# A change to a kernel

A Trainium2 kernel in Tile. Each change is traced through the code before it is run; then its result is given, and at the end why.

## The inputs

From the reference program:

~~~python
D_MODEL = 1024
BATCH = 1
SEQ = 1024
DEPTH = 1
CHUNK = 64
D_SSM = D_MODEL // 2
SSM_GROUP = 16
N_GROUPS = D_SSM // SSM_GROUP
STATE = 64
N_HEADS = 8
HEAD_DIM = 64
D_ATTN = N_HEADS * HEAD_DIM
D_IN = D_SSM + 3 * D_ATTN
D_FF = 4 * D_MODEL
Q_BLOCK = 128
EPS = 1e-6
DT_MIN = 1e-3
DT_MAX = 1e-1
kernel_name = "hybrid_s5_stickbreaking_gated_block"
_drawn_inputs = setup_inputs
def setup_inputs(seed: int = 0) -> dict:
    key = jax.random.key(seed)
    ks = jax.random.split(key, 22)
    f32 = jnp.float32
    def nrm(k, shape, scale):
        return jax.random.normal(k, shape, f32) * scale
    x = nrm(ks[0], (BATCH, SEQ, D_MODEL), 1.0)
    norm_mix = 1.0 + nrm(ks[1], (DEPTH, D_MODEL), 0.02)
    w_in = nrm(ks[2], (DEPTH, D_MODEL, D_IN), D_MODEL ** -0.5)
    A_re = -0.5 + nrm(ks[3], (DEPTH, N_GROUPS, STATE), 0.01)
    A_im = jnp.pi * jnp.arange(STATE, dtype=f32) + nrm(ks[4], (DEPTH, N_GROUPS, STATE), 0.01)
    log_dt = jax.random.uniform(ks[5], (DEPTH, N_GROUPS), f32, math.log(DT_MIN), math.log(DT_MAX))
    B_re = nrm(ks[6], (DEPTH, N_GROUPS, STATE, SSM_GROUP), (2 * SSM_GROUP) ** -0.5)
    B_im = nrm(ks[7], (DEPTH, N_GROUPS, STATE, SSM_GROUP), (2 * SSM_GROUP) ** -0.5)
    C_re = nrm(ks[8], (DEPTH, N_GROUPS, SSM_GROUP, STATE), STATE ** -0.5)
    C_im = nrm(ks[9], (DEPTH, N_GROUPS, SSM_GROUP, STATE), STATE ** -0.5)
    D_skip = nrm(ks[10], (DEPTH, D_SSM), 1.0)
    w_glu = nrm(ks[11], (DEPTH, D_SSM, D_SSM), D_SSM ** -0.5)
    b_glu = nrm(ks[12], (DEPTH, D_SSM), 0.02)
    w_up_ssm = nrm(ks[13], (DEPTH, D_SSM, D_MODEL), D_SSM ** -0.5)
    w_up_attn = nrm(ks[14], (DEPTH, D_ATTN, D_MODEL), D_ATTN ** -0.5)
    w_gate = nrm(ks[15], (DEPTH, D_MODEL, 2 * D_MODEL), D_MODEL ** -0.5)
    b_gate = nrm(ks[16], (DEPTH, 2 * D_MODEL), 0.02)
    w_out = nrm(ks[17], (DEPTH, D_MODEL, D_MODEL), D_MODEL ** -0.5)
    norm_mlp = 1.0 + nrm(ks[18], (DEPTH, D_MODEL), 0.02)
    w_ff1 = nrm(ks[19], (DEPTH, D_MODEL, D_FF), D_MODEL ** -0.5)
    w_ff2 = nrm(ks[20], (DEPTH, D_FF, D_MODEL), D_FF ** -0.5)
    norm_final = 1.0 + nrm(ks[21], (D_MODEL,), 0.02)
    return {"x": x, "norm_mix": norm_mix, "w_in": w_in, "A_re": A_re, "A_im": A_im,
            "log_dt": log_dt, "B_re": B_re, "B_im": B_im, "C_re": C_re, "C_im": C_im,
            "D_skip": D_skip, "w_glu": w_glu, "b_glu": b_glu, "w_up_ssm": w_up_ssm,
            "w_up_attn": w_up_attn, "w_gate": w_gate, "b_gate": b_gate, "w_out": w_out,
            "norm_mlp": norm_mlp, "w_ff1": w_ff1, "w_ff2": w_ff2, "norm_final": norm_final}
def setup_inputs(seed=0):
    import zlib
    import numpy as np
    out = dict(_drawn_inputs(seed))
    spreads = {}
    factors = {'norm_mix': 5.266,
     'A_re': 200.0,
     'A_im': 79.128,
     'log_dt': 81.368,
     'B_re': 157.36,
     'B_im': 155.744,
     'C_re': 155.568,
     'C_im': 160.472,
     'b_glu': 29.336,
     'b_gate': 8.0,
     'norm_mlp': 3.335,
     'norm_final': 21.186}
    for name, (base, spread) in spreads.items():
        noise = np.random.default_rng([zlib.crc32(name.encode()), seed]).standard_normal(out[name].shape)
        drawn = base * np.exp(spread * noise) if base else spread * noise
        out[name] = __import__('jax').numpy.asarray(drawn.astype(out[name].dtype))
    for name, factor in factors.items():
        out[name] = (out[name] * factor).astype(out[name].dtype)
    return out
~~~

## The kernel

This version passes the check below. Parts that the changes do not touch are left out, as marked.

~~~python
import math
from contextlib import ExitStack
import concourse.bass as bass
import concourse.tile as tile
from concourse import mybir
from concourse._compat import with_exitstack
F32 = mybir.dt.float32
F32R = mybir.dt.float32r
BF16 = mybir.dt.bfloat16
I32 = mybir.dt.int32
AF = mybir.ActivationFunctionType
ALU = mybir.AluOpType
PSUM = bass.MemoryType.PSUM
P = 128
T = 1024
D = 1024
KB = D // P
TB = T // P
NH = 8
GP = 16
L = 8
EPS = 1e-6
MASKED = -1.0e30
MAGIC = 12582912.0
GATES = list(range(16))
PLAIN = 1
BEFORE_Y = 18
SUMS_EACH = 3
BESIDE_Y = 4
LOADS = [(2, 3), (6, 0)]
ONACT = ()
TLO = (0, 1, 2, 3)
TTAG = ("raw", "q", "raw", "q")
ADDG = (1,)
SUMG = (3, 5, 6, 7)
SQA = (0, 2, 3, 4, 6)
LOV = (3,)
BETWEEN = ["", "", "", "", "0", "1", "2", "3"]
WOV = ()
WOR = ["raw", "raw", "raw", "q", "raw", "q", "raw", "q"]
WOA = (0, 1)
WOAT = (5, 6)
MGG = ()
LAGS = (6, 7)
SLOTS = {"raw": 2, "w": 6, "q": 3, "h": 8, "a": 24, "e": 6, "t": 2}
BANKS = {"mm": 2, "z": 3, "tr": 2, "av": 1}
@with_exitstack
def layer_kernel(ctx: ExitStack, tc: tile.TileContext, a, out):
    nc = tc.nc
    V, G, S, PE = nc.vector, nc.gpsimd, nc.scalar, nc.tensor
    cp = ctx.enter_context(tc.tile_pool(name="const", bufs=1))
    sb = ctx.enter_context(tc.tile_pool(name="slots", bufs=1))
    pp = ctx.enter_context(tc.tile_pool(name="psum", bufs=1, space=PSUM))
    dp = ctx.enter_context(tc.tile_pool(name="dram", bufs=1, space=bass.MemoryType.DRAM))
    count = [0]
    def stored(x, queue):
        count[0] += 1
        d = dp.tile([P, 1024], F32, tag=f"dram{count[0]}", name=f"dram{count[0]}")
        queue.dma_start(d, x)
        return d
    def load(src, tag):
        x = slot(tag)
        nc.sync.dma_start(x, src)
        return x
    def slot(tag, dtype=F32, cols=1024):
        count[0] += 1
        return sb.tile([P, cols], dtype, tag=tag, bufs=SLOTS[tag], name=f"{tag}{count[0]}")
    def bank(tag, dtype=F32):
        count[0] += 1
        return pp.tile([P, 512], dtype, tag=tag, bufs=BANKS[tag], name=f"{tag}{count[0]}")
    def f32(x):
        return x.bitcast(F32)
    iext = cp.tile([P, 15, 16], F32, name="iext")
    G.memset(iext, 0.0)
    G.affine_select(out=iext[:, 0:8, :].rearrange("p a b -> p (a b)"),
                    in_=iext[:, 0:8, :].rearrange("p a b -> p (a b)"),
                    compare_op=ALU.not_equal, fill=1.0, base=0, pattern=[[-1, P]], channel_multiplier=1)
    iflat = iext.rearrange("p a b -> p (a b)")
    ident = iflat[:, 0:P]
    identb = cp.tile([P, P], BF16, name="identb")
    V.tensor_copy(identb, ident)
    maskb = cp.tile([P, P], BF16, name="maskb")
    G.memset(maskb, 0.0)
    G.affine_select(out=maskb, in_=maskb, compare_op=ALU.is_gt, fill=MASKED, base=0, pattern=[[-1, P]],
                    channel_multiplier=1)
    vec = cp.tile([P, 36], F32, name="vec")
    ones = cp.tile([P, 1], F32, name="ones")
    V.memset(ones, 1.0)
    S.activation(ones, ones, AF.Sqrt)
    def load_w(src, tag="w"):
        return split_w(load(src, "raw"), tag)
    def split_w(raw, tag="w"):
        hi, lo = slot(tag, F32R), slot(tag, F32R)
        S.activation(hi, raw, AF.Copy)
        G.tensor_tensor(lo, raw, f32(hi), op=ALU.subtract)
        return hi, lo
    def ts(o, x, s1, op0, s2=None, op1=None, eng=None):
        if op1 is None:
            (eng or V).tensor_scalar(o, x, s1, None, op0=op0)
        else:
            (eng or V).tensor_scalar(o, x, s1, s2, op0=op0, op1=op1)
    def tt(o, x, y, op, eng=None):
        (eng or V).tensor_tensor(o, x, y, op=op)
    def stt(o, x, s, y, op0, op1):
        V.scalar_tensor_tensor(o, x, s, y, op0=op0, op1=op1)
    def mm3(ps, lh, rh, first, last, step=None):
        PE.matmul(ps, lhsT=lh[0], rhs=rh[0], start=first, stop=False)
        if step:
            step()
        PE.matmul(ps, lhsT=lh[0], rhs=rh[1], start=False, stop=False)
        if step:
            step()
        PE.matmul(ps, lhsT=lh[1], rhs=rh[0], start=False, stop=last)
    def at(x, *idx):
        return tuple(y[idx] for y in x)
    def project_T(wt, act, nkb, half, tag, off=0):
        ps = bank(tag)
        ht = slice(half * 512, half * 512 + 512)
        for kb in range(nkb):
            ws = slice(off + kb * P, off + kb * P + P)
            mm3(ps, at(wt, slice(None), ws), at(act[kb], slice(None), ht), kb == 0, kb == nkb - 1)
        return ps
    stat = cp.tile([P, 8, 8], F32, name="stat")
    def rstd_of(tb, n):
        ss, m, s, y, t = (stat[:, i, tb:tb + n] for i in range(5))
        V.tensor_scalar(m, ss, 1.0 / D, EPS, op0=ALU.mult, op1=ALU.add)
        S.activation(s, m, AF.Sqrt)
        V.reciprocal(y, s)
        V.tensor_tensor(t, y, y, op=ALU.mult)
        V.tensor_tensor(t, t, m, op=ALU.mult)
        V.tensor_scalar(t, t, -0.5, 1.5, op0=ALU.mult, op1=ALU.add)
        V.tensor_tensor(y, y, t, op=ALU.mult)
        return y
    def square_sum(nat, tb, junk, on_act):
        ss = stat[:, 0, tb:tb + 1]
        if on_act:
            S.activation(junk, nat, AF.Square, accum_out=ss)
        else:
            V.scalar_tensor_tensor(junk, nat, 1.0, nat, op0=ALU.mult, op1=ALU.mult, accum_out=ss)
    def normed(nat, tb, tag):
        ys = [slot(tag) for _ in nat]
        for i, (x, y) in enumerate(zip(nat, ys)):
            square_sum(x, tb + i, y, i == 0 or tb % 4 == 0)
        r = rstd_of(tb, len(nat))
        for i, (x, y) in enumerate(zip(nat, ys)):
            V.tensor_scalar(y, x, r[:, i:i + 1], None, op0=ALU.mult)
        return ys
    def transposed(ys, tb, write, pairs=((0, 1), (2, 3), (4, 5), (6, 7))):
        n = len(ys)
        for kbs in pairs:
            ps = bank("tr")
            for j in range(2):
                for i in range(n):
                    PE.transpose(ps[:, (n * j + i) * P:(n * j + i + 1) * P], ys[i][:, kbs[j] * P:(kbs[j] + 1) * P],
                                 ident)
            write(kbs, tb, [ps[:, j * n * P:(j + 1) * n * P] for j in range(2)])
    def gain(gcol, kb):
        return vec[:, gcol + kb:gcol + kb + 1]
    def split_into(dst, gcol):
        def write(kbs, tb, parts):
            for kb, pj in zip(kbs, parts):
                hi, lo = dst(kb, tb)
                S.activation(hi, pj, AF.Copy, scale=gain(gcol, kb))
                V.scalar_tensor_tensor(lo, pj, gain(gcol, kb), f32(hi), op0=ALU.mult, op1=ALU.subtract)
        return write
# ... lines 166 to 169 left out
    def load_in(n):
        for tb in range(len(xs), len(xs) + n):
            xs.append(load(a["x"][tb * P:(tb + 1) * P, :], "e" if tb < 6 else "t"))
    for n, m in LOADS:
        load_in(n)
        for j in range(len(raw_w), len(raw_w) + m):
            raw_w.append(load(a["wqkv"][4 * j], "raw" if j < 2 else "q"))
    nc.sync.dma_start(sm[:, 0:48], a["ssm_v"])
    last_norm = [None]
    def norm_in(tb):
        for i in range(2):
            square_sum(xs[tb + i], tb + i, slot("w"), tb + i in SQA)
        r = rstd_of(tb, 2)
        for i in range(2):
            last_norm[0] = V.tensor_scalar(xs[tb + i], xs[tb + i], r[:, i:i + 1], None, op0=ALU.mult)
    def turn_in(kb, tb, n):
        ps = bank(("tr", "tr", "z", "z", "av")[kb % 5])[:, 0:n * P]
        for i in range(n):
            PE.transpose(ps[:, i * P:(i + 1) * P], xs[tb + i][:, kb * P:(kb + 1) * P], ident)
        hi, lo = at(uT[kb], slice(None), slice(tb * P, (tb + n) * P))
        S.activation(hi, ps, AF.Copy, scale=gain(0, kb))
        V.scalar_tensor_tensor(lo, ps, gain(0, kb), f32(hi), op0=ALU.mult, op1=ALU.subtract)
    norm_in(0)
    w_of = [(slot("a", F32R), slot("a", F32R)) for _ in range(3)]
    for (hi, lo), x in zip(w_of, raw_w):
        S.activation(hi, x, AF.Copy)
    for o in range(0, 1024, 256):
        for (hi, lo), x in zip(w_of, raw_w):
            tt(lo[:, o:o + 256], x[:, o:o + 256], f32(hi[:, o:o + 256]), ALU.subtract, G)
    raw_w = w_of
    raws = [slot("q") for _ in range(3)]
    def raw_out(r, ps, half):
        S.activation(r[:, half * 512:half * 512 + 512], ps, AF.Copy)
    ps = [bank("mm"), bank("mm"), bank("z")]
    for tb in (0, 2):
# ... lines 205 to 207 left out
        for kb in range(KB):
            for p, wt in zip(ps, raw_w):
                ws = slice(kb * P, kb * P + P)
                mm3(p[:, tk], at(wt, slice(None), ws), at(uT[kb], slice(None), tk), kb == 0, kb == KB - 1)
        if tb == 0:
            norm_in(2)
    for r, p in zip(raws, ps):
        raw_out(r, p, 0)
    norm_in(4)
# ... lines 217 to 220 left out
    raw_of = {}
    for j, (r, wt) in enumerate(zip(raws, raw_w)):
        raw_out(r, project_T(wt, uT, KB, 1, "mm"), 1)
        raw_of[j, 0] = stored(r, nc.sync)
    nc.sync.dma_start(pk, a["ssm_bc"])
    gates = {}
    for m in GATES[0:PLAIN]:
        wt, g = load_w(a["wgate"][m], "a"), slot("raw")
        for half in range(2):
            ps = project_T(wt, uT, KB, half, "mm")
# ... lines 231 to 235 left out
    def small(n=1):
        i = nsm[0]
        nsm[0] += n
        x = sm[:, i * 16:(i + n) * 16]
        return x if n == 1 else x.rearrange("p (n c) -> p n c", n=n)
    with tc.issue_after(last_norm[0].ins):
        pv = small(3)
        lre, lim, ldt = pv[:, 0], pv[:, 1], pv[:, 2]
        def rounded(x, scale):
            n = small()
            ts(n, x, scale, ALU.mult)
            ts(n, n, MAGIC, ALU.add)
            ts(n, n, MAGIC, ALU.subtract)
            return n
        def horner(z, coef):
            q = small()
            ts(q, z, coef[-1], ALU.mult)
            for c in coef[-2::-1]:
                stt(q, q, c, z, ALU.add, ALU.mult)
            return q
        def exp_parts(x):
            xc = small()
            ts(xc, x, -88.0, ALU.max, 89.0, ALU.min)
            n = rounded(xc, 1.4426950408889634)
            r = small()
# ... lines 261 to 275 left out
        dt, _ = exp_parts(ldt)
# ... lines 277 to 293 left out
        cm1, st = small(), small()
# ... lines 295 to 303 left out
        def set_im(l, writer):
            writer(apm[:, l, 1])
            ts(apm[:, l, 0], apm[:, l, 1], -1.0, ALU.mult)
        set_im(0, lambda o: tt(o, er, st, ALU.mult))
        wi = apm[:, 0, 1]
        for l in range(1, 10):
# ... lines 310 to 312 left out
            tt(pr[l], t1, t2, ALU.subtract)
            set_im(l, lambda o: stt(o, ar, 2.0, ai, ALU.mult, ALU.mult))
        den, cfr, cfi = small(), small(), small()
        tt(t1, lre, lre, ALU.mult)
# ... lines 317 to 340 left out
    def bc(x, q, n):
        return x[:, q * 4:q * 4 + 4].unsqueeze(2).unsqueeze(3).to_broadcast([P, 4, n, 16])
    def tmps(n, second):
        w = 4 * n * 16
        o = 512 if second else 0
        return [tmp[:, o + i * w:o + (i + 1) * w].rearrange("p (g n c) -> p g n c", g=4, n=n) for i in range(2)]
    def cmul(dr, di, sr, si, ar, ai, n, conj):
        ta, tb = tmps(n, conj)
        tt(ta, sr, ar, ALU.mult)
        tt(tb, si, ai, ALU.mult)
        tt(dr, ta, tb, ALU.add if conj else ALU.subtract)
        tt(ta, si, ar, ALU.mult)
        tt(tb, sr, ai, ALU.mult)
        tt(di, ta, tb, ALU.subtract if conj else ALU.add)
    aqs = []
    for q in range(4):
# ... lines 357 to 361 left out
        for l in range(3):
            n = 1 << l
            src, dst = slice(8 - n, 8), slice(8 - 2 * n, 8 - n)
            cmul(av[:, 0, :, dst], av[:, 1, :, dst], av[:, 0, :, src], av[:, 1, :, src],
                 bc(pr[l], q, n), bc(apm[:, l, 1], q, n), n, False)
        aqs.append(aq.rearrange("p (r g x) -> p r g x", r=2, g=4))
    for q in range(4):
        gq = slice(q * 4, q * 4 + 4)
        cq = slot("raw")
        cv = cq.rearrange("p (g r s c) -> p g r s c", r=2, g=4, s=L)
        cmul(cv[:, :, 0, 0:1], cv[:, :, 1, 0:1], c_re[:, gq].unsqueeze(2), c_im[:, gq].unsqueeze(2),
             bc(pr[0], q, 1), bc(apm[:, 0, 0], q, 1), 1, True)
        ts(cv[:, :, 1, 0:1], cv[:, :, 1, 0:1], -1.0, ALU.mult)
        for l in range(3):
            n = 1 << l
            src, dst = slice(0, n), slice(n, 2 * n)
            cmul(cv[:, :, 0, dst], cv[:, :, 1, dst], cv[:, :, 0, src], cv[:, :, 1, src],
                 bc(pr[l], q, n), bc(apm[:, l, 1], q, n), n, True)
        cst.append(stored(cq, nc.sync))
    def state_weights(q):
        bq = slot("e")
        for gh in range(2):
            ps = bank("tr")
            for i in range(2):
                for r in range(2):
                    j = i * 2 + r
                    PE.transpose(ps[:, j * P:(j + 1) * P], aqs[q][:, r, gh * 2 + i], ident)
            S.activation(bq[:, gh * 512:(gh + 1) * 512], ps, AF.Copy)
        bst.append(bq.rearrange("p (g r x) -> p g r x", g=4, r=2))
    cb2 = cbd.rearrange("p (g r x) -> p g r x", g=GP, r=2)
    kc = dsk
    def lag(i):
        g, r = i // 2, i % 2
        PE.matmul(lag_ps[:, g * 32:g * 32 + 32], lhsT=aqs[g // 4][:, r, g % 4], rhs=cb2[:, g, r],
                  start=r == 0, stop=r == 1)
# ... lines 397 to 399 left out
    for s in range(L):
        ps = bank("mm")
        for kb in range(KB):
            step = (lambda: lag(next(lags))) if s in LAGS else None
            mm3(ps, at(uT[kb], slice(None), slice(s, T, L)),
                at(wss[kb // 2], slice(None), slice((kb % 2) * 512, (kb % 2) * 512 + 512)), kb == 0, kb == KB - 1, step)
        for j in range(4):
            o = uq[j].rearrange("p (g s c) -> p s g c", g=8, s=L)[:, s]
# ... lines 408 to 413 left out
    for q in range(4):
        x = slot("t")
        for gh in range(2):
# ... lines 417 to 419 left out
            S.activation(x[:, gh * 512:(gh + 1) * 512], ps, AF.Copy)
        xq.append(stored(x, nc.sync))
        s = slot("e")
        sv = s.rearrange("p (r g k) -> p r g k", r=2, g=4)
        V.memset(sv[:, :, :, 0:1], 0.0)
        for r in range(2):
# ... lines 426 to 430 left out
            S.activation(sv[:, r, :, 1:P], ps.rearrange("p (g k) -> p g k", g=4)[:, :, 0:P - 1], AF.Copy)
        sq.append(s)
    lh, rh = slice(0, 512), slice(512, 1024)
    u_of = {n: [at(uT[k + 4 * (n > 1)], slice(None), rh if n == 3 else lh) for k in range(4)] for n in (1, 2, 3)}
    u_of.update({n: [None] * 4 for n in (4, 5, 6, 7)})
    def differences(k):
# ... lines 437 to 443 left out
        for n, x, tag in ((6, g[:, rh], "hwwa"), (7, f[:, rh], "hwwa"), (4, g[:, lh], "hwwq"), (5, f[:, lh], "")):
            if n == 5:
                hi, lo = at(uT[k], slice(None), rh)
            else:
                x2 = slot(tag[k], F32R)
# ... lines 449 to 452 left out
    def pipelined(items, ahead):
        for i in range(len(items) + ahead):
            if i < len(items):
                items[i][0]()
            if i >= ahead:
                items[i - ahead][1]()
                yield
    def projected(blocks):
        st = {}
        src = [a["wgate"][p] if j == "g" else a["wqkv"][4 * j + p] for j, p in blocks]
        def keep(i):
            (j, p), r = blocks[i], st["r"][i]
            if j == "g":
                S.activation(r, r, AF.Sigmoid, bias=vec[:, 16 + p:17 + p])
                gates[p] = stored(r, nc.sync)
            else:
                raw_of[j, p] = stored(r, nc.sync)
        def operands(n):
            if n == 1:
                st["a"] = [load(x, "raw") for x in src]
            a11, a12, a21, a22 = (x[:, o] for x in st["a"] for o in (lh, rh))
            if n == 5:
                st["s"] = slot("a")
                tt(st["s"][:, lh], a21, a22, ALU.add, G if 5 in SUMG else V)
                tt(st["s"][:, rh], st["s"][:, lh], a11, ALU.subtract, G if 6 in SUMG else V)
            if "s" in st:
                s, t = st["s"][:, lh], st["s"][:, rh]
                if n == 7:
                    tt(s, a11, a21, ALU.subtract, G if 7 in SUMG else V)
                elif n == 3:
                    tt(t, a12, t, ALU.subtract, G if 3 in SUMG else V)
            x = a11 if n == 1 else a12 if n == 2 else a22 if n == 4 else s if n in (5, 7) else t
            w = slot("a", F32R)
            S.activation(w[:, lh], x, AF.Copy)
            tt(w[:, rh], x, f32(w[:, lh]), ALU.subtract, V if n in LOV else G)
            st[n] = w
        def product(n):
            ps, w = bank("mm"), st[n]
            for kb in range(4):
                ks = slice(kb * P, kb * P + P)
                mm3(ps, (w[:, lh][:, ks], w[:, rh][:, ks]), u_of[n][kb], kb == 0, kb == 3)
            if n == 1:
                st["r"] = [slot("a"), slot("a")]
            (c11, c12), (c21, c22) = ((r[:, lh], r[:, rh]) for r in st["r"])
            if n == 1:
                S.activation(c21, ps, AF.Copy)
            elif n == 2:
                tt(c11, ps, c21, ALU.add)
            elif n == 5:
                S.activation(c22, ps, AF.Copy)
            elif n == 6:
                tt(c12, ps, c21, ALU.add)
            elif n == 7:
                tt(c21, ps, c12, ALU.add)
                tt(c12, c12, c22, ALU.add, G if 0 in ADDG else V)
                tt(c22, c22, c21, ALU.add, G if 1 in ADDG else V)
            elif n == 3:
                tt(c12, ps, c12, ALU.add)
                keep(0)
            elif n == 4:
                tt(c21, ps, c21, ALU.add)
                keep(1)
        return [(lambda n=n: operands(n), lambda n=n: product(n)) for n in (1, 2, 5, 6, 7, 3, 4)]
    for k in (3, 0, 1, 2):
        differences(k)
    def prefix_sums():
        for l, first in [(l, (2 << l) - 1) for l in range(7)] + [(l, (3 << l) - 1) for l in range(5, -1, -1)]:
            n = (P - 1 - first) // (2 << l) + 1
            gap = 2 << l
            for q in range(4):
                sv = sq[q].rearrange("p (r g k) -> p r g k", r=2, g=4)
                dst = sv[:, :, :, first:first + (n - 1) * gap + 1:gap]
                src0 = first - (1 << l)
                src = sv[:, :, :, src0:src0 + (n - 1) * gap + 1:gap]
                ta, tb = (tree[q % 2][:, i * 8 * n:(i + 1) * 8 * n].rearrange("p (r g k) -> p r g k", r=2, g=4)
# ... lines 528 to 535 left out
    def ssm_y(q):
        c, x, tq = load(cst[q], "h"), load(xq[q], "h"), slot("h")
        tv = tq.rearrange("p (g t c) -> p t g c", g=8, t=L)
        for tb in range(2):
# ... lines 540 to 563 left out
        S.activation(w, w, AF.Sigmoid, scale=2.0 * math.sqrt(2.0 / math.pi) * 0.044715)
# ... lines 565 to 567 left out
        for th in range(2):
# ... lines 569 to 571 left out
            S.activation(rv[:, th * 4:th * 4 + 4], ps.rearrange("p (t k) -> p t k", t=4), AF.Copy)
        yT.append(stored(r, nc.sync))
    rest = [(j, p) for p in range(1, 4) for j in range(3)] + [("g", m) for m in GATES[PLAIN:]]
    fill = pipelined([x for i in range(0, len(rest), 2) for x in projected(rest[i:i + 2])], 2)
    left = len(rest) // 2 * 7 - BEFORE_Y - 4 * BESIDE_Y
    tree = [slot("t"), slot("t")]
    sums = prefix_sums()
    for n in range(BEFORE_Y):
        next(fill)
        for _ in range(SUMS_EACH):
            next(sums, None)
    for _ in sums:
        pass
    for q in range(4):
        ssm_y(q)
        for _ in range(BESIDE_Y):
            next(fill)
    def split(x, tag):
        hi, lo = slot(tag, F32R), slot(tag, F32R)
        S.activation(hi, x, AF.Copy)
        V.tensor_tensor(lo, x, f32(hi), op=ALU.subtract)
        return hi, lo
    ya, heads, coming_in = [], {}, {}
    half_of = [slice(0, 64), slice(64, 128)]
    def head_in(p):
        coming_in[p] = [load(raw_of[j, p], tag) for j, tag in enumerate("hhq")]
    def converted(p):
        q, k, v = coming_in[p]
        vt = slot("h")
        for th in range(2):
            ps = bank("tr")
            for i in range(4):
                j = th * 4 + i
                PE.transpose(ps[:, i * P:(i + 1) * P], v[:, j * P:(j + 1) * P], ident)
            S.activation(vt[:, th * 512:(th + 1) * 512], ps, AF.Copy)
        heads[p] = q, k, vt
    def weights(p, i, ws):
        q, k, _ = heads[p]
# ... lines 610 to 614 left out
        for e in range(2):
            if nch == 1:
                x = slot("e")
                bf.append((x[:, 0:512], x[:, 512:1024]))
            else:
                bf.append((slot("e"), slot("e")))
        for j in range(nch):
            ks = slice(j * cw, (j + 1) * cw)
            last = j == nch - 1
            ps = [bank("z") for _ in range(2)]
            for e, rows in enumerate(half_of):
                PE.matmul(ps[e][:, 0:cw], lhsT=q[rows, it], rhs=k[rows, ks], start=True, stop=not last)
            if last:
# ... lines 628 to 634 left out
        for b, f in bf:
            fr = f[:, 0:wid][:, ::-1]
            V.tensor_tensor_scan(fr, fr, fr, 1.0, op0=ALU.mult, op1=ALU.bypass)
            tt(b[:, 0:wid - 1], b[:, 0:wid - 1], f[:, 1:wid], ALU.mult, V)
            ws.append(b)
        yield
    sums_of, turns = [None], [0, None]
    def attended(p, i, ws):
        vt = heads[p][2]
        wts = {}
        def turned(jp):
            blocks = [(j, e) for j in range(2 * jp, min(2 * jp + 2, i + 1)) for e in range(2)]
            ps = bank("tr")
            for n, (j, e) in enumerate(blocks):
                PE.transpose(ps[:, n * P:(n + 1) * P], ws[e][:, j * P:(j + 1) * P], ident)
            w = len(blocks) * P
            if turns[0] % 2 == 0:
                turns[1] = slot("t")
            wt = turns[1][:, turns[0] % 2 * 512:turns[0] % 2 * 512 + 512]
            turns[0] += 1
            S.activation(wt[:, 0:w], ps[:, 0:w], AF.Copy)
            wts[jp] = wt
        def product(jp):
            if jp == 0 and i % 4 == 0:
                sums_of[0] = bank("av")
            o, wt = sums_of[0][:, i % 4 * P:(i % 4 + 1) * P], wts[jp]
            for n, j in enumerate(range(2 * jp, min(2 * jp + 2, i + 1))):
                for e, rows in enumerate(half_of):
                    PE.matmul(o[rows], lhsT=vt[:, j * P + e * 64:j * P + e * 64 + 64],
                              rhs=wt[:, (2 * n + e) * P:(2 * n + e + 1) * P], start=j == 0, stop=j == i)
            if jp == i // 2 and i % 4 == 3:
                if i == 3:
                    ya.append(slot("q"))
                S.activation(ya[p][:, i // 4 * 512:i // 4 * 512 + 512], sums_of[0], AF.Copy)
                if p < 3 and i == 7:
                    ya[p] = stored(ya[p], nc.sync)
        return [(lambda jp=jp: turned(jp), lambda jp=jp: product(jp)) for jp in range(i // 2 + 1)]
    units = [(p, i) for p in range(4) for i in range(TB)]
    head_in(0)
    converted(0)
    ws = []
    for _ in weights(0, 0, ws):
        pass
    late = None
    for k, (p, i) in enumerate(units):
        if i == 4 and p < 3:
            head_in(p + 1)
        if i == 7 and p < 3:
            converted(p + 1)
        ws_next = []
        coming = weights(*units[k + 1], ws_next) if k + 1 < len(units) else iter(())
        next(coming, None)
        steps = attended(p, i, ws)
        here = left * (k + 1) // len(units) - left * k // len(units)
        for n, (turned, product) in enumerate(steps):
            turned()
            for _ in range(here * (n + 1) // len(steps) - here * n // len(steps)):
                next(fill, None)
            if late:
                late()
            late = product
            next(coming, None)
        for _ in coming:
# ... lines 698 to 700 left out
    for _ in fill:
        pass
    def gated(fb, y, wup, m, tag):
        if fb % 2 == 0:
            ups[0] = load_w(a[wup][fb // 2])
        g, o = load(gates[m], "q"), slot(tag)
        for half in range(2):
            ht = slice(half * 512, half * 512 + 512)
            pu = project_T(ups[0], y, 4, half, "z", off=(fb % 2) * 512)
            tt(o[:, ht], pu, g[:, ht], ALU.mult)
        return o
    ups = [None]
    yT = [load(y, "a") for y in yT]
    ysp = [split(x, "a") for x in yT]
    sig = []
    for m in range(4):
# ... lines 717 to 719 left out
        for half in range(2):
            ht = slice(half * 512, half * 512 + 512)
            ps = project_T(wt, ysp, 4, half, "mm", off=(m % 2) * 512)
            S.activation(o[:, ht], ps, AF.Sigmoid, bias=vec[:, 32 + m:33 + m])
        sig.append(o)
    ys = []
    for m in range(4):
        tt(sig[m], sig[m], yT[m], ALU.mult)
        ys.append(split(sig[m], "h"))
    yap = [split(load(x, "t") if p < 3 else x, "a") for p, x in enumerate(ya)]
    m1 = [gated(fb, ys, "wups", fb, "e" if fb < 4 else "a") for fb in range(KB)]
    wo, mg = [], []
    def load_wo(kb):
        raw = load(a["wout"][kb], WOR[kb])
        wo.append([slot("a" if kb in WOA else "w", F32R), slot("a", F32R)])
        for fh, x in enumerate(wo[kb]):
            y = raw[:, fh * 512:fh * 512 + 512]
            S.activation(x[:, 0:512], y, AF.Copy)
            tt(x[:, 512:1024], y, f32(x[:, 0:512]), ALU.subtract, V if kb in WOV else G)
    for fb in range(KB):
        o = gated(fb, yap, "wupa", KB + fb, "q")
        tt(o, o, m1[fb], ALU.add, G if fb in MGG else V)
        mg.append([])
        for half, tag in ((0, "eeeeeett"[fb]), (1, "a")):
            x, y = slot(tag, F32R), o[:, half * 512:half * 512 + 512]
            S.activation(x[:, 0:512], y, AF.Copy)
            tt(x[:, 512:1024], y, f32(x[:, 0:512]), ALU.subtract)
            mg[fb].append(x)
        for _ in range(WOAT.count(fb)):
            load_wo(len(wo))
    hs = []
    while len(wo) < KB:
        load_wo(len(wo))
    def load_x(tb, tag):
        x = slot(tag)
        nc.sync.dma_start(x, a["x"][tb * P:(tb + 1) * P, :])
        hs.append(x)
    def out_proj(tbs, steps={}, fhs=(0, 1), tags=("mm", "mm", "z", "z")):
        parts = [(tb, fh, bank(tag)) for (tb, fh), tag in zip([(tb, fh) for tb in tbs for fh in fhs], tags)]
        for kb in range(KB):
            for tb, fh, ps in parts:
                x, o, y = mg[kb][tb // 4], tb % 4 * P, wo[kb][fh]
                mm3(ps, (x[:, o:o + P], x[:, 512 + o:512 + o + P]), (y[:, 0:512], y[:, 512:1024]), kb == 0, kb == KB - 1)
            if kb in steps:
                steps[kb]()
        for tb, fh, ps in parts:
            o = hs[tb][:, fh * 512:fh * 512 + 512]
            tt(o, ps, o, ALU.add)
    NC = 16
    NS = 7
    cut = [slot("a" if kb < 6 else "h", F32R) for kb in range(KB)]
    b_of = {1: cut[0:4], 2: cut[4:8], 3: [], 4: [], 5: [], 6: [], 7: []}
    def halves(x, o, n=256):
        return x[:, o:o + n], x[:, 512 + o:512 + o + n]
    def first_half(tb):
        transposed(normed(hs[tb:tb + 2], tb, "q"), tb, split_into(lambda kb, t: halves(cut[kb], t * P), 8))
    def second_half(kbs, tb, parts):
        o, m = (tb - 4) * P, parts[0].shape[-1]
        k = kbs[0]
        if tb == 4:
            for i, n in enumerate((5, 7, 6, 3, 4)):
                b_of[n].append(slot("waaa"[k] if 5 * k + i < 16 else "te"[i % 2], F32R))
        f, t = slot("e"), slot("e")
        f4 = [f[:, i * m:i * m + m] for i in range(4)]
        t4 = [t[:, i * m:i * m + m] for i in range(4)]
        for i, j in ((0, k), (3, k + 4)):
            hi, lo = halves(cut[j], o, m)
            tt(f4[i], f32(hi), f32(lo), ALU.add, G)
        S.activation(f4[1], parts[0], AF.Copy, scale=gain(8, k))
        S.activation(f4[2], parts[1], AF.Copy, scale=gain(8, k + 4))
        tt(t[:, 0:2 * m], f[:, m:3 * m], f[:, 0:2 * m], ALU.subtract)
        tt(t4[2], f4[2], t4[0], ALU.subtract)
# ... lines 792 to 796 left out
    def load_ff1(c, j, tag=None):
        return load(a["wff1"][2 * c + j], tag or ("raw" if c % 2 == 0 else "e"))
    banks8 = ["z", "mm", "tr", "z", "mm", "tr", "z", "av"]
    nb = [0]
    def next_bank():
        nb[0] += 1
        return bank(banks8[nb[0] % 8])
    def ff1(c, raw, tag="q"):
        st = {}
        eng = V if c < 2 else G
        def sum_a(n):
            k1 = raw[0]
            a11, a12 = k1[:, lh], k1[:, rh]
            if n in (1, 2):
                return a11 if n == 1 else a12
            a21, a22 = raw[1][:, lh], raw[1][:, rh]
            if n == 4:
                return a22
# ... lines 815 to 817 left out
            if n == 5:
                tt(s, a21, a22, ALU.add, eng)
                tt(t, s, a11, ALU.subtract, eng)
            elif n == 7:
                tt(s, a11, a21, ALU.subtract, eng)
            elif n == 3:
                tt(t, a12, t, ALU.subtract, eng)
            return {5: s, 6: t, 7: s, 3: t}[n]
        def square(x, i):
            stt(x, x, 0.0, x, ALU.max, ALU.mult)
            hid[c][i] = stored(x, nc.scalar)
        def parts(n, tag="a"):
            x = sum_a(n)
            w = slot(tag, F32R)
            S.activation(w[:, lh], x, AF.Copy)
            tt(w[:, rh], x, f32(w[:, lh]), ALU.subtract, V if n in (1, 4) or c < 2 else G)
            st[n] = w
        def begin(n, tag_ps=None):
            st["ps", n] = bank(tag_ps) if tag_ps else next_bank()
        def step(n, kb):
            w, y = st[n], b_of[n][kb]
            ks = slice(kb * P, kb * P + P)
            mm3(st["ps", n], (w[:, lh][:, ks], w[:, rh][:, ks]), (y[:, lh], y[:, rh]), kb == 0, kb == 3)
        def finish(n):
# ... lines 842 to 844 left out
            if n == 5:
                st["r"].append(slot("q"))
            r1, r2 = st["r"][0], st["r"][-1]
            c11, c21, c12, c22 = r1[:, lh], r1[:, rh], r2[:, lh], r2[:, rh]
            if n == 1:
                S.activation(c11, ps, AF.Copy)
                S.activation(c21, ps, AF.Copy)
            elif n == 2:
                tt(c11, ps, c11, ALU.add)
            elif n == 5:
                S.activation(c22, ps, AF.Copy)
            elif n == 6:
                tt(c12, ps, c21, ALU.add)
            elif n == 7:
                tt(c21, ps, c12, ALU.add)
                tt(c12, c12, c22, ALU.add)
                tt(c22, c22, c21, ALU.add)
            elif n == 3:
                tt(c12, ps, c12, ALU.add)
                square(r2, 1)
            elif n == 4:
                tt(c21, ps, c21, ALU.add)
                square(r1, 0)
        def product(n, tag_ps=None):
            begin(n, tag_ps)
            for kb in range(4):
                step(n, kb)
            finish(n)
        return parts, product, begin, step, finish
    hid = [[None, None] for _ in range(NC)]
    for tb in range(6):
        load_x(tb, "h")
    ys = {}
    def rest():
        ys[4] = normed(hs[4:6], 4, "q")
        load_x(6, "a")
        load_x(7, "a")
    def second(tb, *ks):
        return lambda: transposed(ys[tb], tb, second_half, [(k, k + 4) for k in ks])
    out_proj((0, 1))
    out_proj((2, 3), {2: lambda: first_half(0)})
    f1 = [ff1(0, [load_ff1(0, j, "raw") for j in range(2)], "a")]
    out_proj((4, 5), {2: lambda: first_half(2)})
    for n, tag in ((1, "t"), (2, "t"), (5, "q"), (6, "e")):
        f1[0][0](n, tag)
    out_proj((6, 7), {0: rest}, (0,))
    raws = [load_ff1(1, 0, "w")]
    f1.append(ff1(1, raws, "a"))
    def more():
        second(4, 3)()
        for n in (1, 2):
            f1[1][0](n)
    out_proj((6, 7), {0: second(4, 0), 3: second(4, 1), 5: second(4, 2), 7: more}, (1,), ("z", "z"))
    ys[6] = normed(hs[6:8], 6, "q")
    f1[0][0](7)
    second(6, 0, 1)()
    second(6, 2, 3)()
    for c in range(2):
        for n in (1, 2):
            f1[c][1](n, ("mm", "z")[n - 1])
    raws.append(load_ff1(1, 1))
    for n, tag in ((5, "mm"), (6, "z"), (7, "z")):
        f1[0][2](n, tag)
    for kb in range(4):
        for n in (5, 6, 7):
            f1[0][3](n, kb)
    for n in (5, 6, 7):
        f1[0][4](n)
    def ff1_item(c, n):
        def operands():
            if c == len(f1):
                f1.append(ff1(c, [load_ff1(c, j) for j in range(2)]))
            f1[c][0](n)
        return operands, lambda: f1[c][1](n)
    for _ in pipelined([ff1_item(c, n) for c in range(NC) for n in ((3, 4), (5, 6, 7, 3, 4), (1, 2, 5, 6, 7, 3, 4))[min(c, 2)]], 2):
        pass
    def split_half(x, n, tag, eng):
        if n == 512:
            o = slot(tag, F32R)
            hi, lo = o[:, lh], o[:, rh]
        else:
            hi, lo = slot(tag, F32R), slot(tag, F32R)
        S.activation(hi, x, AF.Copy)
        eng.tensor_tensor(lo, x, f32(hi), op=ALU.subtract)
        return hi, lo
    accs = {n: [slot("a"), slot("a")] for n in (1, 5, 6)}
    def acc_of(n, r):
        if n in accs:
            return accs[n][r // 2][:, (r % 2) * 512:(r % 2) * 512 + 512]
        return {2: hs[r][:, lh], 3: hs[r][:, rh], 4: hs[4 + r][:, lh], 7: hs[4 + r][:, rh]}[n]
    def ff2(first, parts):
        sts = [{} for _ in parts]
        def sums(n, st, nk, qa, qb):
            a11, a12, a21, a22 = qa
            b11, b12, b21, b22 = qb
            if n == 5:
                x = [slot("raw" if nk == 2 else "q") for _ in range(2)]
                y = [slot("t") for _ in range(2)] if nk == 2 else x
                st["s"], st["t"] = (i[:, 0:nk * 512] for i in x)
                st["s3"], st["t3"] = (i[:, 1024 - nk * 512:] for i in y)
            if n in (1, 2):
                return {1: (a11, b11), 2: (a12, b21)}[n]
            if n == 7:
                s, t = st["s3"], st["t3"]
                tt(s, a11, a21, ALU.subtract)
                tt(t, b22, b12, ALU.subtract, G)
                return s, t
            s, t = st["s"], st["t"]
            if n == 5:
                tt(s, a21, a22, ALU.add)
                tt(t, b12, b11, ALU.subtract, G)
                return s, t
            if n == 6:
                tt(s, s, a11, ALU.subtract)
                tt(t, b22, t, ALU.subtract, G)
                return s, t
            if n == 3:
                tt(s, a12, s, ALU.subtract)
                return s, b22
            tt(t, b21, t, ALU.subtract, G)
            return a22, t
        ops = {}
        def operands(n):
            ops[n] = []
            for st, (nk, qa, qb) in zip(sts, parts):
                x, y = sums(n, st, nk, qa, qb)
                xa, yb = split_half(x, nk * 512, "w", V), split_half(y, nk * 512, "e", G)
                ops[n] += [(xa, yb, k * 512) for k in range(nk)]
        def product(n):
            for r in range(4):
                ps = next_bank()
                for i, (xa, yb, o) in enumerate(ops[n]):
                    mm3(ps, at(xa, slice(None), slice(o + r * P, o + (r + 1) * P)),
                        at(yb, slice(None), slice(o, o + 512)), i == 0, i == len(ops[n]) - 1)
                o = acc_of(n, r)
                if first and n in accs:
                    S.activation(o, ps, AF.Copy)
                else:
                    tt(o, ps, o, ALU.add)
        return operands, product
    def load_ff2(g):
        at_a, at_b = [hid[2 * g + j // 2][j % 2] for j in (0, 2, 1, 3)], [a["wff2"][4 * g + j] for j in range(4)]
        qa, qb = [None] * 4, [None] * 4
        for i, j in ((2, 1), (3, 0), (0, 3), (1, 2)):
            qa[i] = load(at_a[i], "a")
            qb[j] = load(at_b[j], "a")
        parts = [(2, qa, qb)]
        if g == NS - 1:
            ha, hb = (load(hid[NC - 2][j], "a") for j in range(2))
            w1, w2 = (load(a["wff2"][4 * NS + j], "a") for j in range(2))
            parts.append((1, [ha[:, lh], ha[:, rh], hb[:, lh], hb[:, rh]], [w1[:, lh], w1[:, rh], w2[:, lh], w2[:, rh]]))
        return parts
    for r in range(4):
        tt(acc_of(4, r), acc_of(4, r), acc_of(7, r), ALU.subtract)
    groups = []
    def ff2_item(g, n):
        def operands():
            while len(groups) < min(g + 2, NS):
                k = len(groups)
                groups.append(ff2(k == 0, load_ff2(k)))
            groups[g][0](n)
        return operands, lambda: groups[g][1](n)
    gf = slot("q")
    nc.sync.dma_start(gf, a["gfin"].partition_broadcast(P))
    last, wt = [], []
    def sums_of_products():
        for r in range(4):
            p1, p5, p6 = (acc_of(n, r) for n in (1, 5, 6))
            tt(p6, p6, p1, ALU.add)
            tt(acc_of(2, r), acc_of(2, r), p1, ALU.add, G)
            tt(p5, p5, p6, ALU.add)
            tt(p6, p6, acc_of(7, r), ALU.add)
            tt(acc_of(7, r), acc_of(7, r), p5, ALU.add)
            tt(acc_of(3, r), acc_of(3, r), p5, ALU.add, G)
            tt(acc_of(4, r), acc_of(4, r), p6, ALU.add)
    def last_parts():
        res = [load(hid[NC - 1][j], "a") for j in range(2)]
        wt.extend(load_w(a["wff2"][4 * NS + 2 + j], "e") for j in range(2))
        last.extend(split_half(x, 1024, "a", V) for x in res)
    steps = [ff2_item(g, n) for g in range(NS) for n in ((5, 1, 6, 3, 7, 2, 4) if g < NS - 1 else (5, 1, 6, 7, 3, 4, 2))]
    steps.insert(-3, (lambda: None, sums_of_products))
    for _ in pipelined(steps + [(last_parts, lambda: None)], 2):
        pass
    def scaled(tb, o, sums):
        h = hs[tb]
        m, s, y, t = (stat[:, 4 + i, tb:tb + 1] for i in range(4))
        ts(m, sums[0], 1.0 / D, ALU.mult, EPS, ALU.add)
        for x in sums[1:]:
            stt(m, x, 1.0 / D, m, ALU.mult, ALU.add)
        S.activation(s, m, AF.Sqrt)
        V.reciprocal(y, s)
        stt(t, y, y, m, ALU.mult, ALU.mult)
        ts(t, t, -0.5, ALU.mult, 1.5, ALU.add)
        tt(y, y, t, ALU.mult)
        S.activation(o[:, lh], h[:, lh], AF.Copy, scale=y)
        if tb in ONACT:
            S.activation(o[:, rh], h[:, rh], AF.Copy, scale=y)
        else:
            stt(o[:, rh], h[:, rh], y, gf[:, rh], ALU.mult, ALU.mult)
        nc.sync.dma_start(out[tb * P:(tb + 1) * P, lh], o[:, lh])
        nc.sync.dma_start(out[tb * P:(tb + 1) * P, rh], o[:, rh])
    for tb in (0, 4, 1, 5, 2, 6, 3, 7):
        o = slot("a")
        h = hs[tb]
        sums = []
        for f0, f1 in ((0, 512), (512, 1024)) if tb != 7 else ((0, 512), (512, 768), (768, 1024)):
            ft = slice(f0, f1)
            ps = next_bank()[:, 0:f1 - f0]
            for j in range(2):
                mm3(ps, at(last[tb // 4], slice(None), slice(j * 512 + tb % 4 * P, j * 512 + tb % 4 * P + P)),
                    at(wt[j], slice(None), ft), j == 0, j == 1)
            tt(h[:, ft], ps, h[:, ft], ALU.add)
            sums.append(stat[:, len(sums), tb:tb + 1])
            S.activation(o[:, ft], h[:, ft], AF.Square, accum_out=sums[-1])
            if f0 == 0 or tb in ONACT:
                tt(h[:, ft], h[:, ft], gf[:, ft], ALU.mult, G)
        scaled(tb, o, sums)
def lay(np, i):
    c = np.ascontiguousarray
    def tiles(w):
        k, m = w.shape
        return c(w.reshape(k // P, P, m // P, P).transpose(2, 1, 0, 3).reshape(m // P, P, k))
    def tiles2(w):
        t = tiles(w)
        return c(t.reshape(t.shape[0] // 2, 2, P, t.shape[2]).transpose(0, 2, 1, 3).reshape(t.shape[0] // 2, P, -1))
    def cols(v):
        return v.reshape(-1, P).T
    def pair(v):
        return v.reshape(GP, 2, 64, -1).transpose(1, 2, 0, 3).reshape(P, -1)
    w_in, w2 = i["w_in"][0], i["w_ff2"][0]
    ldt = np.broadcast_to(i["log_dt"][0][:, None], (32, 64))
    return {
        "x": c(i["x"][0]),
        "vec": c(np.concatenate([cols(i["norm_mix"][0]), cols(i["norm_mlp"][0]), cols(i["b_gate"][0]),
                                 cols(i["b_glu"][0])], 1)),
        "gfin": c(i["norm_final"].reshape(1, D)),
        "dskip": c(i["D_skip"][0].reshape(1, 512)),
        "ssm_v": c(np.concatenate([pair(i["A_re"][0]), pair(i["A_im"][0]), pair(ldt)], 1)),
        "ssm_bc": c(np.concatenate([pair(i["B_re"][0]), pair(i["B_im"][0]),
                                    pair(i["C_re"][0].transpose(0, 2, 1)),
                                    pair(i["C_im"][0].transpose(0, 2, 1))], 1)),
        "wssm": c(w_in[:, 0:512].reshape(4, 2, P, 512).transpose(0, 2, 1, 3).reshape(4, P, 1024)),
        "wqkv": tiles(w_in[:, 512:]),
        "wgate": tiles(i["w_gate"][0]),
        "wglu": tiles2(i["w_glu"][0]),
        "wups": tiles2(i["w_up_ssm"][0]),
        "wupa": tiles2(i["w_up_attn"][0]),
        "wout": c(i["w_out"][0].reshape(KB, P, D)),
        "wff1": tiles(i["w_ff1"][0]),
        "wff2": c(np.concatenate([w2[0:28 * P].reshape(7, 2, 2, P, 2, 512).transpose(0, 1, 4, 3, 2, 5)
                                  .reshape(28, P, D), w2[28 * P:].reshape(4, P, D)], 0)),
    }
def kernel(**inputs):
    import numpy as np
    import concourse.bacc as bacc
    from concourse.bass_utils import run_bass_kernel_spmd
    arrays = lay(np, {k: np.asarray(v) for k, v in inputs.items()})
    nc = bacc.Bacc("TRN2", target_bir_lowering=False, num_devices=1)
    aps = {k: nc.dram_tensor(k, list(v.shape), mybir.dt.from_np(v.dtype), kind="ExternalInput").ap()
           for k, v in arrays.items()}
    out = nc.dram_tensor("out", [T, D], F32, kind="ExternalOutput").ap()
    with tile.TileContext(nc) as tc:
        layer_kernel(tc, aps, out)
    r = run_bass_kernel_spmd(nc, [arrays], core_ids=[0])
    return r.results[0]["out"].reshape(1, T, D)
~~~

## The check

Each version is built for the chip and then run in the instruction-level simulator with its race detector on. The run must end, and the outputs must be finite and agree with the reference within bounds. A version can fail by a data race, a semaphore race, a deadlock, NaN or inf, wrong values, a read of memory that it has not written, or a refusal by the build. The simulator fills memory that was never written with NaN and refuses most reads of bytes that still belong to an earlier tile. Tile gives a tile its slot at its first write; tiles of one tag take their slots in the order in which the code first writes them, while other ready work may be reordered; a deadlock over slots is found when the kernel is built.

## Change 1, to the kernel above

~~~diff
--- before.py
+++ after.py
@@ -933,22 +933,19 @@
             return accs[n][r // 2][:, (r % 2) * 512:(r % 2) * 512 + 512]
         return {2: hs[r][:, lh], 3: hs[r][:, rh], 4: hs[4 + r][:, lh], 7: hs[4 + r][:, rh]}[n]
     def ff2(first, parts):
-        sts = [{} for _ in parts]
-        def sums(n, st, nk, qa, qb):
+        sts, banks = [{} for _ in parts], {}
+        def sums(n, st, nk, qa, qb, tag):
             a11, a12, a21, a22 = qa
             b11, b12, b21, b22 = qb
             if n == 5:
-                x = [slot("raw" if nk == 2 else "q") for _ in range(2)]
-                y = [slot("t") for _ in range(2)] if nk == 2 else x
-                st["s"], st["t"] = (i[:, 0:nk * 512] for i in x)
-                st["s3"], st["t3"] = (i[:, 1024 - nk * 512:] for i in y)
+                x = [slot(tag) for _ in range(2)] if nk == 2 else [slot("q")] * 2
+                st["s"], st["t"] = x[0][:, 0:nk * 512], x[1][:, 1024 - nk * 512:]
             if n in (1, 2):
                 return {1: (a11, b11), 2: (a12, b21)}[n]
             if n == 7:
-                s, t = st["s3"], st["t3"]
-                tt(s, a11, a21, ALU.subtract)
-                tt(t, b22, b12, ALU.subtract, G)
-                return s, t
+                tt(a21, a11, a21, ALU.subtract)
+                tt(b12, b22, b12, ALU.subtract, G)
+                return a21, b12
             s, t = st["s"], st["t"]
             if n == 5:
                 tt(s, a21, a22, ALU.add)
@@ -964,46 +961,55 @@
             tt(t, b21, t, ALU.subtract, G)
             return a22, t
         ops = {}
-        def operands(n):
-            ops[n] = []
-            for st, (nk, qa, qb) in zip(sts, parts):
-                x, y = sums(n, st, nk, qa, qb)
-                xa, yb = split_half(x, nk * 512, "w", V), split_half(y, nk * 512, "e", G)
-                ops[n] += [(xa, yb, k * 512) for k in range(nk)]
-        def product(n):
-            for r in range(4):
-                ps = next_bank()
-                for i, (xa, yb, o) in enumerate(ops[n]):
+        def operands(n, k):
+            nk, qa, qb = parts[k]
+            x, y = sums(n, sts[k], nk, qa, qb, ("raw", "t")[k])
+            ops[n, k] = split_half(x, nk * 512, "w", V), split_half(y, nk * 512, "e", G)
+        def product(n, k):
+            xa, yb = ops[n, k]
+            if k == 0:
+                banks[n] = [next_bank() for _ in range(4)]
+            nk = parts[k][0]
+            for r, ps in enumerate(banks[n]):
+                for i in range(nk):
+                    o = i * 512
                     mm3(ps, at(xa, slice(None), slice(o + r * P, o + (r + 1) * P)),
-                        at(yb, slice(None), slice(o, o + 512)), i == 0, i == len(ops[n]) - 1)
-                o = acc_of(n, r)
-                if first and n in accs:
-                    S.activation(o, ps, AF.Copy)
-                else:
-                    tt(o, ps, o, ALU.add)
+                        at(yb, slice(None), slice(o, o + 512)), k == 0 and i == 0, k == len(parts) - 1 and i == nk - 1)
+                if k == len(parts) - 1:
+                    o = acc_of(n, r)
+                    if first and n in accs:
+                        S.activation(o, ps, AF.Copy)
+                    else:
+                        tt(o, ps, o, ALU.add)
         return operands, product
-    def load_ff2(g):
-        at_a, at_b = [hid[2 * g + j // 2][j % 2] for j in (0, 2, 1, 3)], [a["wff2"][4 * g + j] for j in range(4)]
-        qa, qb = [None] * 4, [None] * 4
-        for i, j in ((2, 1), (3, 0), (0, 3), (1, 2)):
-            qa[i] = load(at_a[i], "a")
-            qb[j] = load(at_b[j], "a")
-        parts = [(2, qa, qb)]
-        if g == NS - 1:
+    def load_ff2(gs):
+        srcs, parts = [], []
+        for g in gs:
+            parts.append((2, [None] * 4, [None] * 4))
+            srcs.append(([hid[2 * g + j // 2][j % 2] for j in (0, 2, 1, 3)], [a["wff2"][4 * g + j] for j in range(4)]))
+        for (i, j) in ((2, 1), (3, 0), (0, 3), (1, 2)):
+            for (_, qa, qb), (at_a, at_b) in zip(parts, srcs):
+                qa[i] = load(at_a[i], "a")
+                qb[j] = load(at_b[j], "a")
+        if gs[-1] == NS - 1:
             ha, hb = (load(hid[NC - 2][j], "a") for j in range(2))
             w1, w2 = (load(a["wff2"][4 * NS + j], "a") for j in range(2))
             parts.append((1, [ha[:, lh], ha[:, rh], hb[:, lh], hb[:, rh]], [w1[:, lh], w1[:, rh], w2[:, lh], w2[:, rh]]))
         return parts
     for r in range(4):
         tt(acc_of(4, r), acc_of(4, r), acc_of(7, r), ALU.subtract)
+    teams = [(0, 1), (2, 3), (4, 5), (6,)]
     groups = []
-    def ff2_item(g, n):
+    def come(g):
+        if len(groups) == g < len(teams):
+            groups.append(ff2(g == 0, load_ff2(teams[g])))
+    def ff2_item(g, n, k):
         def operands():
-            while len(groups) < min(g + 2, NS):
-                k = len(groups)
-                groups.append(ff2(k == 0, load_ff2(k)))
-            groups[g][0](n)
-        return operands, lambda: groups[g][1](n)
+            come(g)
+            groups[g][0](n, k)
+            if n == 7 and k == 1:
+                come(g + 1)
+        return operands, lambda: groups[g][1](n, k)
     gf = slot("q")
     nc.sync.dma_start(gf, a["gfin"].partition_broadcast(P))
     last, wt = [], []
@@ -1021,8 +1027,8 @@
         res = [load(hid[NC - 1][j], "a") for j in range(2)]
         wt.extend(load_w(a["wff2"][4 * NS + 2 + j], "e") for j in range(2))
         last.extend(split_half(x, 1024, "a", V) for x in res)
-    steps = [ff2_item(g, n) for g in range(NS) for n in ((5, 1, 6, 3, 7, 2, 4) if g < NS - 1 else (5, 1, 6, 7, 3, 4, 2))]
-    steps.insert(-3, (lambda: None, sums_of_products))
+    steps = [ff2_item(g, n, k) for g in range(len(teams)) for n in (5, 1, 6, 7, 3, 4, 2) for k in range(2)]
+    steps.insert(-6, (lambda: None, sums_of_products))
     for _ in pipelined(steps + [(last_parts, lambda: None)], 2):
         pass
     def scaled(tb, o, sums):
~~~

### Trace

1. The diff, hunk by hunk.
 - `sums` takes a `tag`. For `nk == 2` it uses two tiles of "raw" (k=0) or "t" (k=1); for `nk == 1` it uses one "q" tile twice. `st["s3"]` and `st["t3"]` go, and n=7 now writes into `a21` and `b12` in place.
 - `operands` and `product` take a part index k. Four PSUM banks are kept in `banks[n]` from part 0 to part 1, and the evacuation happens at the last part.
 - `load_ff2` takes a list of groups, so a two-group team loads 16 tiles of tag "a".
 - `teams` and `come` are new, and `ff2_item` takes a part index k. Team g+1 is loaded inside the operands of `n == 7 and k == 1`.
 - `steps` has the order 5,1,6,7,3,4,2 with k in 0,1. The insert index moves from -3 to -6.

2. In-place n=7: is `a21` or `b12` read afterwards? The order is 5, 1, 6, 7, 3, 4, 2. After 7, n=3 reads a12, `s` and b22; n=4 reads a22, `t` and b21; n=2 reads a12 and b21. Neither overwritten tile appears. n=5, which reads both, comes earlier. The values are right.

3. `s` and `t`. n=5 gives s=a21+a22 and t=b12-b11. n=6 gives s-a11 and b22-t. n=3 gives a12-s, and n=4 gives b21-t. For `nk == 2`, t is `x[1][:, 0:1024]`. For `nk == 1`, s is columns 0:512 and t is 512:1024 of the same tile, which are disjoint. "raw" has 2 slots and "t" has 2, one pair per part. The shapes agree.

4. Accumulation over parts. `start` is set only for `k == 0 and i == 0`, and `stop` only at the last part's last i. Each r owns a whole bank, and the PSUM rule of the Trainium skill page "PSUM — Partial Sum Buffer" (the first matmul's flag clears the bits of its bank only) keeps the four open groups apart. The bits stay set between part 0 and part 1, so part 1 adds. This is correct.

5. `steps.insert(-6, ...)`. The last six items are 3,3,4,4,2,2 with both parts each, so `sums_of_products` follows n=7 of the last team. Later additions into accumulators 3, 4 and 2 commute with it. This closes.

6. PSUM ring. `banks8` has z,mm,tr,z,mm,tr,z,av, matching 3+2+2+1 banks. Each n takes four consecutive entries, so n=5, 6 and 3 take window X while n=1 and 7 take the complementary window Y. In the normal case X of n=6 is evacuated before n=3 asks. That depends on the n=6 evacuation being able to run.

7. Tag "a", 24 slots, first team. Live: hs[6] and hs[7] (2), plus 16 loads of team 0. `accs` is declared early, but its six tiles get slots only at their first write, which is the `S.activation(o, ps, AF.Copy)` of the first team. 2+16+6=24. Does it fit over time? The order of first writes decides.

8. `pipelined(..., 2)` by hand. Items: 0=(5,0), 1=(5,1), 2=(1,0), 3=(1,1), 4=(6,0), 5=(6,1), 6=(7,0), 7=(7,1), 8=(3,0), 9=(3,1), 10=(4,0), 11=(4,1), 12=(2,0), 13=(2,1).
 - i=0: operands 0, where `come(0)` issues 16 loads.
 - i=3: operands 3, then product 1, which first writes accs[5] (2 slots).
 - i=5: product 3, which first writes accs[1] (2 slots).
 - i=7: operands 7 calls `come(1)`, putting the first writes of 16 more "a" tiles into the code. Only then comes product 5, which first writes accs[6].

 Thus the two accs[6] tiles stand behind all 16 loads of team 1 in tag "a".

9. When can those 16 loads and the first accs[6] tile hold slots? hs takes 2, accs[5] and accs[1] take 4, team 1 takes 16 and one accs[6] tile takes 1, which is 23. At most one tile of team 0 may still be live. After operands 7, a11, a21, b11 and b12 of both parts are free (8), and 8 remain. n=3 operands free b22 twice, n=4 operands free a22 twice, and a12 and b21 of both parts remain until n=2. So operands 12 must finish, and part of operands 13 as well.

10. Can operands 12 finish without the n=6 evacuation? Each item takes 2 "w" and 2 "e" tiles, and each tag has 6 slots, so three items fit. Item 12 needs the slots of item 9, whose last reader is product 9 = (3,1). That product writes all four banks of n=3, and they are first written by product 8 = (3,0).

11. Are four banks available for n=3? The n=6 banks (window X) are full and cannot be evacuated, because the copies into accs[6] wait for "a" slots. n=7 evacuates into hs, so window Y is free. n=3 wants X's tags from Y's banks. If X contains av, the only av bank is held by n=6. If X lacks av, then n=3 wants four banks among z, mm and tr, while Y holds av and only three of those. For every offset of `nb`, at least one bank is missing. Product 8 cannot complete, so items 8, 9 and 10 keep all six "w" and "e" slots and even operands 11 are held.

12. The cycle: accs[6] first write → slots behind team 1's loads → release of team 0's a12/b21 → operands 12 → "w"/"e" of item 9 → product 9 → banks of n=3 → evacuation of n=6 → accs[6] first write. Could reordering break it? Other ready work may move, but first writes within a tag keep code order, and every other link is a data or slot dependency.

13. Did the former structure have this? There the third load set came with operands of item 7 (group 1, n=5), and accs[5], [1] and [6] were written by products 0, 1 and 2, traced before it. In the new structure the next team's load, now inside the operands of item 7, is traced ahead of the n=6 product.

14. Tail places. Later teams have all six accs already placed, so their loads simply wait for releases. `last_parts` needs 4 "e" beside item (2,0) with 2 and item (2,1) with 1; one release from a product that does not depend on it suffices. The former last group held 3+3 there, a tighter case. The omitted lines of `finish` and `sum_a` do not enter.

15. Weighing: the arithmetic, in-place writes and accumulation flags all close. The slot cycle of step 12 in team 0 holds for any bank offset and any schedule, so the forecast is that the build finds a deadlock over slots.

Verdict before the run: it deadlocks (chance of passing: 4 in 100).

### Result

The version deadlocked.

~~~text
DeadlockException: Deadlock detected!
Tile tr1552_9496 (needed by I-9500, InstMatmult from kernel.py::107) is waiting for a slot of tag 'tr' of pool 'psum' (bufs=2); all of that tag's slots are held by tr1512_9315, tr1515_9318.
Tile w1568_9597 (needed by I-9599, InstActivation from kernel.py::927) is waiting for a slot of tag 'w' of pool 'slots' (bufs=6); all of that tag's slots are held by w1536_9414, w1537_9415, w1544_9451, w1545_9452, w1560_9561, w1561_9562.
Tile e1570_9601 (needed by I-9603, InstActivation from kernel.py::927) is waiting for a slot of tag 'e' of pool 'slots' (bufs=6); all of that tag's slots are held by e1538_9418, e1539_9419, e1546_9455, e1547_9456, e1562_9565, e1563_9566.
Tile a1453_9093 (needed by I-9391, InstActivation from kernel.py::981) is waiting for a slot of tag 'a' of pool 'slots' (bufs=24); all of that tag's slots are held by a1070_6559, a1071_6561, a1449_9089, a1450_9090, a1451_9091, a1452_9092, a1470_9129, a1471_9131, a1520_9353, a1521_9355, a1522_9357, a1523_9359, a1524_9361, a1525_9363, a1526_9365, a1527_9367, a1528_9369, a1529_9371, a1530_9373, a1531_9375, a1532_9377, a1533_9379, a1534_9381, a1535_9383.
If the tiles on a line above must be live at the same time, raise bufs= for their tag or give some of them another tag.
  line 1112, in kernel: with tile.TileContext(nc) as tc:
~~~

## Trying a fix

Step 12 found this cycle. The waiting tile a1453 is the first accs[6] tile. Tag "a" holds two hs, four accs, sixteen team 1 loads and team 0's a1470 and a1471. Team 1's loads can be traced after product (6,1), which n == 3, k == 0 supplies.

~~~diff
--- before.py
+++ after.py
@@ -1008,5 +1008,5 @@
             come(g)
             groups[g][0](n, k)
-            if n == 7 and k == 1:
+            if n == 3 and k == 0:
                 come(g + 1)
         return operands, lambda: groups[g][1](n, k)
~~~

Item (3,0) calls operands after product (6,1) is traced, so both accs[6] tiles precede team 1's loads: 2 hs + 16 loads + 6 accs = 24 slots. The n=6 banks can then be evacuated and n=3 proceeds. The data flow is unchanged. The remaining risk is the tail, where the last items and last_parts want seven "e" tiles of six, but product (2,0) releases two without needing the waiting one. A pass is likely. Chance of passing: 88 in 100.

The patched version passed the check.

The run confirms that the build orders all slots and that the outputs pass. The patch cures the fault for the check (it was not run on a chip) and keeps the teams, giving up only one item of lead for the next team's loads. Product (6,1) is where both `accs[6]` tiles are first written. By the code's order, `n == 3 and k == 1` would serve too; that was not run.

## Why change 1 failed

The stated rule decides it: a tile gets its slot at its first write, and within a tag the first writes keep code order, so declaring `accs` early reserves nothing. Before the change two groups of eight loads, two hs and six accumulator tiles made 2+16+6=24. Products 0, 1 and 2 were traced before the third group's loads, which then waited on releases only. With two items for each n, the product that first writes `accs[6]` became product 5, traced just after the operands that load team 1.

On a chip. The build stops while the instructions are being ordered, so no program exists and nothing reaches a chip.

The trace in hindsight. The forecast was right, and steps 8 and 9 decided it.

Step 10 is false where it says "Item 12 needs the slots of item 9", and so is step 11's "items 8, 9 and 10 keep all six". The message shows the "w" and "e" tiles of items 8, 9 and 12 held (`w1536`, `w1544`, `w1560` and partners). Items 10 and 11 had given theirs back, so step 11's "even operands 11 are held" fails too. Their products, of n=4, need no `tr` bank and could run past the stuck matmuls of n=3.

In step 12 the link through operands 12 is therefore false: they had run, and part 0's a12 and b21 were free. The operands of item 13 are stuck, at `w1568`, and so part 1's a12 and b21 (`a1470`, `a1471`) stay held. They wait for slots held by items 8, 9 and 12, whose products all need a `tr` bank. The cycle closes all the same.

Step 11 left the bank offset open. `tr1512` and `tr1515` are the first and fourth banks of n=6, which settles window X as tr, z, mm, tr.

To carry over. When a change moves loads and other first writes of one tag past each other, list the first writes of that tag in code order. Check that each tile can get its slot from a release that does not itself depend on that tile. A long-lived accumulator holds no place until it is first written, however early it is declared.
